# A change to a kernel

A Trainium2 kernel in Tile. Each change is traced through the code before it is run; then its result is given, and at the end why.

## The inputs

From the reference program:

~~~python
D_MODEL = 1024
BATCH = 1
SEQ = 512
DEPTH = 2
DEC_BATCH = 8
DEC_SEQ = 4
PAST_LEN = 2048
PAGE_SIZE = 128
N_HEADS = 16
HEAD_DIM = D_MODEL // N_HEADS
D_FF = 4 * D_MODEL
CONV_WIDTH = 31
N_A = DEPTH // 2
N_B = DEPTH - N_A
Q_BLOCK = 128
LN_EPS = 1e-5
DEEPNORM_ALPHA = (2.0 * DEPTH) ** 0.25
DEEPNORM_BETA = (8.0 * DEPTH) ** -0.25
BIAS_HI = -4.0
BIAS_LO = -9.0
kernel_name = 'yoco_conformer_stickbreaking_decoder_step'
~~~

The reference program's inputs, by name, type and shape:

~~~text
x_prompt: float32 [1, 512, 1024]
x_sample: float32 [8, 4, 1024]
c_prompt: float32 [1, 1024]
c_sample: float32 [8, 1024]
state_conv: float32 [1, 8, 30, 1024]
cache_k: float32 [160, 128, 16, 64]
cache_v: float32 [160, 128, 16, 64]
page_table: int32 [8, 16]
ada_w: float32 [2, 2, 1024, 3072]
ada_b: float32 [2, 2, 3072]
ln_g: float32 [2, 2, 1024]
ln_b: float32 [2, 2, 1024]
mlp_w1: float32 [2, 1024, 4096]
mlp_w2: float32 [2, 4096, 1024]
conv_pw1_w: float32 [1, 1024, 2048]
conv_pw1_b: float32 [1, 2048]
conv_dw_w: float32 [1, 31, 1024]
conv_dw_b: float32 [1, 1024]
conv_ln_g: float32 [1, 1024]
conv_ln_b: float32 [1, 1024]
conv_pw2_w: float32 [1, 1024, 1024]
w_kv: float32 [1024, 2048]
attn_wq: float32 [1, 1024, 1024]
attn_wo: float32 [1, 1024, 1024]
attn_bias: float32 [1, 16]
~~~

## The kernel

This version passes the check below. Parts that the changes do not touch are left out, as marked.

~~~python
import itertools
from contextlib import ExitStack
import concourse.bass as bass
import concourse.tile as tile
from concourse import mybir
from concourse._compat import with_exitstack
F32 = mybir.dt.float32
F32R = mybir.dt.float32r
BF16 = mybir.dt.bfloat16
I32 = mybir.dt.int32
AF = mybir.ActivationFunctionType
ALU = mybir.AluOpType
PSUM = bass.MemoryType.PSUM
DRAM = bass.MemoryType.DRAM
P = 128
D = 1024
KT = 8
T = 512
NS = 8
NQ = 4
ST = NS * NQ
FF = 4096
H = 16
HD = 64
CW = 31
NPG = 16
NPOOL = 160
DEC_COST = 7.0
CLK0 = -20.0
EARLY = 0
SMP_COST = 2.9
LAG = 3
H_CV = 0
H_0A = 0
H_0B = 0
H_1A = 1
A10_LATE = 1
DGB = 4
KTB = 2
STB = 3
LN_PRI = 100
CIN = 0
EIN = 4
CV_COST = 5.0
LN_COST = 16.0
DN_COST = 5.2
ML_COST = 2.6
AT_COST = 16.0
ALPHA = 4.0 ** 0.25
EPS = 1e-5
QSC = 0.125
NEG = -1e30
R_LNG = 12
R_LNB = 16
R_PWB = 20
R_DWB = 22
R_CG = 23
R_CB = 24
R_DW = 25
NR = 56
# ... lines 61 to 104 left out
):
# ... lines 106 to 109 left out
    vec = nc.vector
    dma = nc.sync.dma_start
    pdma = nc.gpsimd.dma_start
    def pool(stack, name, side=None, **kw):
        kw.setdefault("bufs", 1)
        return stack.enter_context(tc.tile_pool(name=name, side=side, **kw))
    base = pool(ctx, "base", "left")
    wp = pool(ctx, "wp", "left")
    pp = pool(ctx, "pp", "left")
    sp = pool(ctx, "sp", "right")
    ps = pool(ctx, "ps", space=PSUM)
    dr = pool(ctx, "dr", space=DRAM)
    done = set()
    def pm(name="pm"):
        return ps.tile([P, 512], F32, tag="pm", bufs=3, name=name)
    def aux(name="aux"):
        return ps.tile([P, 512], F32, tag="aux", bufs=4, name=name)
    def lnp(name):
        return ps.tile([P, 512], F32, tag="ln", bufs=1, name=name)
    def ring(name="ring"):
        return sp.tile([P, 2048], F32, tag="ring", bufs=4, name=name)
    def stmp(shape, name, tag="stmp", bufs=2, dt=F32):
        return sp.tile(shape, dt, tag=tag, bufs=bufs, name=name)
    def tmp(name="tmp"):
        return pp.tile([P, 512], F32, tag="tmp", bufs=4, name=name)
    def vtiles():
        return [pp.tile([P, T], F32, tag="v", bufs=KT, name="v") for _ in range(KT)]
# ... lines 137 to 140 left out
    crow = pl0.tile([32, D], F32, name="crow")
# ... lines 142 to 144 left out
    c1 = base.tile([P, C1_W], F32, name="c1")
# ... lines 146 to 150 left out
    identb = base.tile([P, P], BF16, name="identb")
    causalb = base.tile([P, P], BF16, name="causalb")
    vec.tensor_copy(identb, ident)
    vec.tensor_copy(causalb, c1[:, 224:352])
    ones32 = base.tile([P, 32], F32, name="ones32")
    vec.memset(ones32, 1.0 / D)
    onesm = base.tile([P, P], F32, name="onesm")
    vec.memset(onesm, 1.0)
    meanm = base.tile([P, P], F32, name="meanm")
    vec.memset(meanm, 1.0 / D)
    cmb = base.tile([P, P], F32, name="cmb")
    vec.memset(cmb, 1.0 / 32)
    first_blk = [ring("adaw").rearrange("p (k s c) -> p k s c", k=KT, s=2) for _ in range(4)]
    def ada_load(blk, kt):
        for o in range(2):
            src = ada_w[0, 0, :, o * D + kt * P : o * D + kt * P + P]
            dma(blk[:, :, o, :], src.rearrange("(k p) c -> p k c", p=P))
    ada_load(first_blk[0], 0)
    prow = pl0.tile([64, D], F32, name="prow")
# ... lines 170 to 177 left out
    xs_row = pl0.tile([32, D], F32, name="xs_row")
    pdma(xs_row, x_sample.rearrange("s q d -> (s q) d"))
    csig = pl0.tile([32, D], F32, name="csig")
# ... lines 181 to 184 left out
        for kt in range(1 + hf, 2 + 2 * hf):
            ada_load(first_blk[kt], kt)
    last_act = act(csig, crow, AF.Sigmoid)
    vec.tensor_tensor(csig, csig, crow, op=ALU.mult)
    cT = base.tile([P, KT, 32], F32, name="cT")
    pt = aux("pt_c")
# ... lines 191 to 193 left out
    prm = base.tile([P, NR, KT], F32, name="prm")
    aln = base.tile([P, 8, KT], F32, name="aln")
    def pcol(row, kt):
        return prm[:, row, kt : kt + 1]
    def ada_group(load, bias, name):
# ... lines 199 to 208 left out
        pt = aux("adat_" + name)
# ... lines 210 to 212 left out
        mod = base.tile([P, 16, 9], F32, name="mod_" + name)
# ... lines 214 to 219 left out
    def bias_cols(name, rows):
        b = base.tile([P, 2, KT], F32, name="bc_" + name)
        for i, r in enumerate(rows):
            vec.tensor_copy(b[:, i, :], prm[:, r, :])
        return b
    def ada_a(l, s):
        def load(blk, k):
            dma(blk, ada_w[l, s, k * P : k * P + P, 0 : 2 * D])
        nm = f"A{l}{s}"
        yield from ada_group(load, bias_cols(nm, (l * 6 + s * 3, l * 6 + s * 3 + 1)), nm)
        mod = mods[nm]
        shift, scale = mod[:, 0:8, :], mod[:, 8:16, :]
        a9 = base.tile([P, KT, 9], F32, name="a9_" + nm)
        b9 = base.tile([P, KT, 9], F32, name="b9_" + nm)
# ... lines 234 to 236 left out
        vec.scalar_tensor_tensor(a9, scale, 1.0, g, op0=ALU.add, op1=ALU.mult)
        vec.scalar_tensor_tensor(b9, scale, 1.0, b, op0=ALU.add, op1=ALU.mult)
        vec.tensor_tensor(b9, b9, shift, op=ALU.add)
        mods["ab" + nm] = (a9, b9)
        done.add("ab" + nm)
    def ada_b_(l):
        def load(blk, k):
            dma(blk.rearrange("p (s c) -> p s c", s=2),
                ada_w[l, :, k * P : k * P + P, 2 * D : 3 * D].rearrange("s p c -> p s c"))
        nm = f"B{l}"
        yield from ada_group(load, bias_cols(nm, (l * 6 + 2, l * 6 + 5)), nm)
        mod = mods[nm]
        vec.tensor_scalar_add(mod, mod, 1.0)
        done.add("g" + nm)
    def gate(l, s):
        return mods[f"B{l}"][:, 8 * s : 8 * s + 8, :]
    def wstage(src, k):
        st = wp.tile([P, 2048], F32, tag="stage", bufs=STB, name="stage")
        nc.scalar.dma_start(st.rearrange("p (k c) -> p k c", k=k), src.rearrange("(k p) c -> p k c", p=P))
        return st.rearrange("p (k c) -> p k c", k=k)
    def wsplit(st, c0, cw, wp=wp):
        k = st.shape[1]
        hi = wp.tile([P, k, cw], F32R, tag="whi", bufs=2, name="whi")
        lo = wp.tile([P, k, cw], F32R, tag="wlo", bufs=2, name="wlo")
        nc.scalar.copy(hi, st[:, :, c0 : c0 + cw])
        vec.tensor_tensor(lo, st[:, :, c0 : c0 + cw], hi.bitcast(F32), op=ALU.subtract)
        return hi, lo
    latest = []
    def mm3(out, whi, wlo, xh, xl, start, stop):
        mm(out, whi, xh, start=start, stop=False)
        mm(out, wlo, xh, start=False, stop=False)
        latest[:] = [mm(out, whi, xl, start=False, stop=stop)]
    def order(ins, after):
        tc.add_manual_dep(ins.ins, after.ins.name,
                          mybir.DependencyInfo(mybir.DependencyClass.NoSync, mybir.DependencyReason.DATA), reason="issue order")
        return ins
    def behind(ins):
        return order(ins, latest[0]) if latest else ins
    def split(src, hi, lo, hi_on_act=False):
        if hi_on_act:
            nc.scalar.copy(hi, src)
        else:
            vec.tensor_copy(hi, src)
        vec.tensor_tensor(lo, src, hi.bitcast(F32), op=ALU.subtract)
    def xtiles(tagp="x"):
        hi = [pp.tile([P, T], F32R, tag=tagp + "hi", bufs=KT, name=tagp + "hi") for _ in range(KT)]
        lo = [pp.tile([P, T], F32R, tag=tagp + "lo", bufs=KT, name=tagp + "lo") for _ in range(KT)]
        return hi, lo
    axd = [dr.tile([KT, P, T], F32, name=f"axd{i}") for i in range(2)]
    class Norm:
        def __init__(self, n=4, pl4=None, psum=None):
            self.n, self.psum = n, psum
            self.st = pp.tile([P, 4, KT, 6], F32, tag="bn", bufs=1, name="bn") if n == 4 else pl4.tile(
                [P, n, KT, 6], F32, tag="bn2", bufs=2, name="bn2")
        def add(self, v, k, ts=None, keep=None):
            blocks = range(self.n) if ts is None else range(ts.start // P, ts.stop // P)
            with tc.high_priority(LN_PRI):
                pt = (self.psum or lnp)("lnT")
                for i in blocks:
                    tr(pt[:, i * P : i * P + P], v[:, i * P : i * P + P], ident)
                for i in blocks:
                    vec.bn_stats(self.st[:, i, k, :], pt[:, i * P : i * P + P])
            if keep is not None:
                for i in blocks:
                    nc.scalar.copy(keep[i], pt[:, i * P : i * P + P])
        def aggregate(self, blocks):
            mv = pp.tile([P, 4, 2], F32, tag="mv", bufs=2, name="mv")
            for i in blocks:
                vec.bn_aggr(mv[:, i, :], self.st[:, i].rearrange("p a b -> p (a b)"))
            return mv
        def spread(self, cols, out):
            for i in range(cols.shape[1]):
                dg = pp.tile([P, P], F32, tag="dg", bufs=DGB, name="dg")
                if i % 2:
                    act(dg, ident, AF.Identity, 0.0, cols[:, i : i + 1])
                else:
                    vec.tensor_scalar_mul(dg, ident, cols[:, i : i + 1])
                mm(out[:, i * P : i * P + P], onesm, dg, start=True, stop=True)
        def bands(self, ts):
            b0, b1 = ts.start // P, ts.stop // P
            with tc.high_priority(LN_PRI):
                mv = self.aggregate(range(b0, b1))
                if b1 - b0 == 4:
                    mb, rb = lnp("mb"), pm("rb")
                else:
                    both = (lnp if b0 else pm)("mrb")
                    mb, rb = both[:, 0:256], both[:, 256:512]
                self.spread(mv[:, b0:b1, 0], mb)
                self.spread(rstd_of(mv[:, b0:b1, 1], b1 - b0), rb)
                return mb, rb
    ALL = slice(0, T)
    def parts(halves):
        return (slice(0, 256), slice(256, 512)) if halves else (ALL,)
    def in_turn(chain, ins):
        if chain:
            order(ins, chain[-1])
        chain.append(ins)
    def normed(t, bands, chain):
        mb, rb = bands
        in_turn(chain, vec.tensor_tensor(t, t, mb, op=ALU.subtract))
        in_turn(chain, vec.tensor_tensor(t, t, rb, op=ALU.mult))
    last_rstd = []
    def rstd_of(var, n):
# ... lines 340 to 344 left out
        vec.tensor_scalar(w.bitcast(I32), ve.bitcast(I32), 1, None, op0=ALU.logical_shift_right)
# ... lines 346 to 349 left out
            vec.tensor_tensor(w, w, vh, op=ALU.mult)
            last_rstd[:] = [vec.scalar_tensor_tensor(y, w, 1.5, y, op0=ALU.add, op1=ALU.mult)]
        return y
    def make_h(n, a_col, b_col, nrm=None, halves=False):
        hi, lo = xtiles()
        chain = []
        for ts in parts(halves):
            w = ts.stop - ts.start
            bands = nrm.bands(ts) if nrm else None
            hs = []
            for k in range(KT + LAG):
                if k < KT:
                    t = n[k][:, ts]
                    if bands:
                        normed(t, bands, chain)
                    act(hi[k][:, ts], t, AF.Identity, scale=a_col(k), bias=b_col(k))
                    h = tmp("h")[:, 0:w]
                    latest_act[:] = [act(h, t, AF.Identity, scale=a_col(k), bias=b_col(k))]
                    hs.append(h)
                if k >= LAG:
                    j = k - LAG
                    in_turn(chain, vec.tensor_tensor(lo[j][:, ts], hs[j], hi[j][:, ts].bitcast(F32), op=ALU.subtract))
        return hi, lo
    latest_act = []
    def make_ax(n, i, spill=None):
        for k in range(KT):
            t = n[k] if spill is None else tmp("axs")
            order(act(t, n[k], AF.Identity, scale=aln[:, i, k : k + 1], bias=aln[:, 4 + i, k : k + 1]), latest_act[0])
            if spill is not None:
                pdma(spill[k], t)
    def load_ax(i, k):
        t = tmp("axl")
        pdma(t, axd[i][k])
        return t
    def sbc(col):
        return col.unsqueeze(2).to_broadcast([P, KT, ST])
    def smod(t9):
        return t9[:, :, 0:8].unsqueeze(3).to_broadcast([P, KT, NS, NQ])
    def s4(t):
        return t.rearrange("p k (s q) -> p k s q", q=NQ)
    def sfm(name, tag, bufs=1):
        return sp.tile([P, KT, ST], F32, tag=tag, bufs=bufs, name=name)
    def s_ln(v, psum=aux):
        for step in range(2):
            src = v
            if step:
                src = sfm("ssq", "ssq")
                act(src, v, AF.Square)
            r = stmp([P, ST], "sred", tag="sred")
            vec.tensor_reduce(r, src.rearrange("p k t -> p t k"), axis=mybir.AxisListType.X, op=ALU.add)
            mp = psum("smp")
            mm(mp[:, 0:ST], meanm, r, start=True, stop=True)
            if step == 0:
                vec.tensor_tensor(v, v, mp[:, 0:ST].unsqueeze(1).to_broadcast([P, KT, ST]), op=ALU.subtract)
        y = rstd_of(mp[:, 0:ST], ST)
        vec.tensor_tensor(v, v, y.unsqueeze(1).to_broadcast([P, KT, ST]), op=ALU.mult)
    def s_mod(n, nm):
        a9, b9 = mods["ab" + nm]
        hT = sfm("hT", "hT", 2)
        vec.tensor_tensor(s4(hT), s4(n), smod(a9), op=ALU.mult)
        vec.tensor_tensor(s4(hT), s4(hT), smod(b9), op=ALU.add)
        return hT
    def s_resid(n, i):
        ax = sfm("sax", "sax")
        vec.tensor_tensor(ax, n, sbc(aln[:, i, :]), op=ALU.mult)
        vec.tensor_tensor(ax, ax, sbc(aln[:, 4 + i, :]), op=ALU.add)
        return ax
    def s_post(yT, ax, l, s):
        v = sfm("sv", "sv", 2)
        vec.tensor_tensor(s4(v), s4(yT), smod(gate(l, s)), op=ALU.mult)
        vec.tensor_tensor(v, v, ax, op=ALU.add)
        return v
    def s_dense_k2(hT, nk, src, fin):
        acc = aux("sd_acc")
        n = nk // 2
        for kk in range(n):
            blk = ring("sw")
            dma(blk.rearrange("p (k c) -> p k c", k=2), src(kk))
            for kp in range(2):
                for c in range(2):
                    g = 2 * kp + c
                    mm(acc[32 * g : 32 * g + 32, :], hT[:, kk * 2 + kp, :],
                       blk[:, kp * D + c * 512 : kp * D + c * 512 + 512],
                       start=(kk == 0), stop=(kk == n - 1), tile_position=(0, 32 * g))
            yield SMP_COST
        sb = stmp([P, 512], "sd_sb", tag="s512")
        nc.scalar.copy(sb, acc)
        fin(sb)
        yield 0.1
    def to_fm(sb, name):
        y = aux(name)
        yv = y[:, 0:256].rearrange("p (c t k) -> p c t k", c=2, t=4)
        for t in range(4):
            mm(yv[:, :, t, :], sb[:, t * P : t * P + P], sel2, start=True, stop=True)
        return y[:, 0:256].rearrange("p (k t) -> p k t", k=KT)
    def s_mlp(n, l):
        hT = s_mod(n, f"A{l}1")
        ax = s_resid(n, l * 2)
        s2 = ExitStack()
        h2 = pool(s2, "s2", "right").tile([P, 32, ST], F32, name="h2T")
        for half in range(2):
            acc = aux("w1_acc")
            for k in range(KT):
                blk = ring("sw1")
                dma(blk, mlp_w1[l, k * P : k * P + P, half * 2048 : half * 2048 + 2048])
                for j in range(4):
                    mm(acc[32 * j : 32 * j + 32, :], hT[:, k, :], blk[:, j * 512 : j * 512 + 512],
                       start=(k == 0), stop=(k == KT - 1), tile_position=(0, 32 * j))
                yield SMP_COST
            sb = stmp([P, 512], "w1_sb", tag="s512")
            act(sb, acc, AF.Relu)
            sb2 = stmp([P, 512], "w1_sb2", tag="s512")
            act(sb2, sb, AF.Square)
# ... lines 463 to 467 left out
        res = []
        def fin(sb):
            res.append(s_post(to_fm(sb, "w2_t"), ax, l, 1))
        yield from s_dense_k2(h2, 32, lambda kk: mlp_w2[l, kk * 256 : kk * 256 + 256, :].rearrange("(k p) c -> p k c", p=P), fin)
# ... lines 472 to 475 left out
    a00 = base.tile([P, KT, 9], F32, name="a00")
    b00 = base.tile([P, KT, 9], F32, name="b00")
# ... lines 478 to 495 left out
    def ada_first(kt):
        us = first_mod if kt == 0 else ada_mm(kt)
        vec.tensor_scalar(b00[:, kt, :], us[:, 0:9], pcol(0, kt), None, op0=ALU.add)
        vec.tensor_scalar(a00[:, kt, :], us[:, 32:41], pcol(1, kt), 1.0, op0=ALU.add, op1=ALU.add)
    first_mod = ada_mm(0)
    pt = aux("pt_p")
# ... lines 502 to 510 left out
    wtap = pl.tile([P, KT, 32], F32, name="wtap")
    p0.close()
    utail = pl.tile([P, KT, CW + 1], F32, name="utail")
    vec.memset(utail, 0.0)
    ud = dr.tile([KT, P, T + 32], F32, name="ud")
# ... lines 516 to 519 left out
    ubuf = [plu.tile([P, T], F32, tag="u", bufs=KT, name="u") for _ in range(KT)]
    for k in range(KT):
        pt = pm("xT")
# ... lines 523 to 532 left out
    vec.tensor_tensor(s4(s_h), s4(xsT), smod(a00), op=ALU.mult)
    vec.tensor_tensor(s4(s_h), s4(s_h), smod(b00), op=ALU.add)
# ... lines 535 to 543 left out
    sfull = sl.tile([P, KT, NS, CW + 3], F32, name="sfull")
    su = sfm("su", "su")
    y = vtiles()
    cnrm = Norm()
    raw = {}
    def conv_load(k):
        raw[k] = pld.tile([P, 4, T + 28], F32, tag="ur", bufs=2, name="ur")
        for j in range(4):
            pdma(raw[k][32 * j : 32 * j + 32], ud[k].rearrange("(g c) t -> c g t", g=4)[:, :, j : j + T + 28])
    def conv(k):
        wk = pld.tile([P, 32, 32], F32, tag="wk", bufs=2, name="wk")
        vec.tensor_tensor(wk, sel4.unsqueeze(1).to_broadcast([P, 32, 32]),
                          wtap[:, k, :].unsqueeze(2).to_broadcast([P, 32, 32]), op=ALU.mult)
        for ts in parts(H_CV and k == KT - 1):
# ... lines 558 to 568 left out
        pt = None
# ... lines 570 to 582 left out
    def sconv(c):
        for t in range(NQ):
            prod = stmp([P, 2, NS, CW], "sprod", tag="s512")
            for i in range(2):
                k = 2 * c + i
                vec.tensor_tensor(prod[:, i], sfull[:, k, :, t : t + CW],
                                  prm[:, R_DW : R_DW + CW, k].unsqueeze(1).to_broadcast([P, NS, CW]), op=ALU.mult)
            vec.tensor_reduce(s4(sy)[:, 2 * c : 2 * c + 2, :, t], prod, axis=mybir.AxisListType.X, op=ALU.add)
    def state_out():
        urow = ring("urow")[0:32, 0:D]
        for c in range(2):
            pt = aux("urow")
            for k in range(4):
                tr(pt[0:32, k * P : k * P + P], su[:, c * 4 + k, :], ident)
            vec.tensor_copy(urow[:, c * 512 : c * 512 + 512], pt[0:32, :])
        for s in range(NS):
            dma(new_conv_sample[0, s, CW - 1 - NQ : CW - 1, :], urow[s * NQ : s * NQ + NQ, :])
    early = itertools.chain(ada_b_(0), ada_a(0, 1), *[(ada_b_(1), ada_a(1, 1), ada_a(1, 0))[i] for i in range(EARLY)])
    for c in range(4):
# ... lines 602 to 632 left out
        if c == 0:
# ... lines 634 to 642 left out
            dwr, dwt = [pld.tile([P, D], F32, tag="wk", bufs=2, name=nm) for nm in ("dwr", "dwt")]
# ... lines 644 to 672 left out
    bq = base.tile([P, 8], F32, name="bq")
# ... lines 674 to 681 left out
    nbq = base.tile([P, 2], F32, name="nbq")
    nc.gpsimd.tensor_scalar_mul(nbq, bq[:, 4:6], -1.0)
    ptab = base.tile([1, NS * NPG], I32, name="ptab")
    pdma(ptab, page_table.rearrange("(o s) g -> o (s g)", o=1))
    bias_p = base.tile([P, 2 * H], F32, name="bias_p")
    pdma(bias_p[:, 0:H], attn_bias.to_broadcast([P, H]))
    nc.gpsimd.tensor_scalar_mul(bias_p[:, H:], bias_p[:, 0:H], -1.0)
    def sample():
# ... lines 690 to 695 left out
        vec.tensor_tensor(hT, hT, sy, op=ALU.mult)
# ... lines 697 to 700 left out
        res = []
        def fin(sb):
            res.append(s_post(to_fm(sb, "pw2_t"), s_ax, 0, 0))
        yield from s_dense_k2(hT, KT, lambda kk: conv_pw2_w[0, kk * 256 : kk * 256 + 256, :].rearrange("(k p) c -> p k c", p=P), fin)
# ... lines 705 to 710 left out
        ax = s_resid(n, 1)
# ... lines 712 to 717 left out
        qr = sq.tile([P, D], F32, name="qr")
        def finq(sb):
            part = [sq.tile([P, D], F32, tag="kt", bufs=KTB, name="qp") for _ in range(2)]
            for g in range(4):
                c = g % 2 * 512
                vec.transpose(part[g // 2][0:32, c : c + 512], sb[32 * g : 32 * g + 32, :])
            vec.tensor_tensor(qr[0:32, :], part[0][0:32, :], part[1][0:32, :], op=ALU.add)
            for a in range(1, 4):
                vec.tensor_copy(qr[32 * a : 32 * a + 32, :], qr[0:32, :])
# ... lines 727 to 742 left out
        c2 = sq.tile([P, C2_W], F32, name="c2")
        dma(c2, c2_d)
        kr = [sq.tile([P, 516], F32, tag="fx", bufs=2, name="kr") for _ in range(2)]
        nka = sq.tile([P, 512], F32, tag="z_s", bufs=2, name="nka")
        nkb, nkc = [sq.tile([P, 512], F32, tag="wT", bufs=2, name="nk") for _ in range(2)]
# ... lines 748 to 767 left out
        vec.tensor_tensor(znb, znb, nmask.unsqueeze(1).to_broadcast([P, 4, 32]), op=ALU.add)
        act(sn, znb, AF.Sigmoid)
        act(rn, znb, AF.Sigmoid, scale=-1.0)
# ... lines 771 to 774 left out
        pt = aux("wnT")
        tr(pt[:, 0:P], sn.rearrange("p a b -> p (a b)"), ident)
        vec.tensor_copy(wnT, pt[:, 0:P])
        oT = sp.tile([P, KT, ST], F32, tag="oT", bufs=1, name="oT")
# ... lines 779 to 792 left out
        f0 = nkc[:, 256:512].rearrange("p (s x) -> p s x", x=32)[:, :, 0:4].rearrange("p s (u h) -> p s u h", h=2)
        f0s = sq.tile([P, NS, 2, 2], F32, name="f0s")
        vec.tensor_tensor(f0s, f0, c2[:, 1292:1294].unsqueeze(1).unsqueeze(1).to_broadcast([P, NS, 2, 2]), op=ALU.max)
        f1 = sq.tile([P, NS, 2], F32, name="f1")
# ... lines 797 to 802 left out
        def page(s, i):
            def load():
                return nc.sync.value_load(ptab[0:1, s * NPG + i : s * NPG + i + 1], min_val=0, max_val=NPOOL - 1)
            if len(issued) < 8:
                return bass.ds(load(), 1)
            with tc.issue_after(issued[-8].ins):
                reg = load()
            return bass.ds(reg, 1)
        def dec_keys(s, f, st):
            if f == 0:
                qb = sq.tile([P, 2, 16, 8, NQ], F32, tag="qb", bufs=1, name="qb")
# ... lines 814 to 826 left out
            for u in range(2):
                rv = raw[u].rearrange("p (f c) -> p f c", f=4)
                for hh in range(2):
                    kt = sq.tile([P, 4, 256], F32, tag="kt", bufs=KTB, name="kt")
# ... lines 831 to 839 left out
        def dec_weights(s, st):
            zt = st["zt"]
            sfx, sz = [], []
            tm = sq.tile([P, 2, 4], F32, tag="tm", bufs=1, name="tm")
            for u in range(2):
                z_s = sq.tile([P, 512], F32, tag="z_s", bufs=2, name="z_s")
                act(z_s, zt[u], AF.Sigmoid, scale=QSC, bias=bq[:, 4 + u : 5 + u])
                fx = sq.tile([P, 516], F32, tag="fx", bufs=2, name="fx")
# ... lines 848 to 856 left out
            fm = sq.tile([P, 2, 4], F32, tag="fm", bufs=1, name="fm")
            vec.tensor_tensor(fm, fp[:, 0:8].rearrange("p (u a) -> p u a", u=2), le4.unsqueeze(1).to_broadcast([P, 2, 4]), op=ALU.max)
            fc = sq.tile([P, 2], F32, tag="fc", bufs=2, name="fc")
# ... lines 860 to 863 left out
            for u in range(2):
# ... lines 865 to 868 left out
                w = sq.tile([P, 4, 4, 32], F32, tag="wT", bufs=2, name="wT")
                nc.scalar.copy(w.rearrange("p f a m -> p (f a m)"), pt)
                st["wT"].append(w)
        def dec_values(s, f, st):
# ... lines 873 to 888 left out
            am = sq.tile([P, 512], F32, tag="z_s", bufs=2, name="am")
            vec.tensor_tensor(am, av, bmask, op=ALU.mult)
            for u in range(2):
# ... lines 892 to 895 left out
                vec.tensor_tensor(oT[:, 4 * u : 4 * u + 4, s * 4 : s * 4 + 4], oT[:, 4 * u : 4 * u + 4, s * 4 : s * 4 + 4],
                                  ot[:, 0:16].rearrange("p (k q) -> p k q", q=4), op=ALU.add)
        sts = [{} for _ in range(NS + 1)]
        for s in range(NS + 1):
            for f in range(4):
                if s < NS:
                    dec_keys(s, f, sts[s])
                    yield DEC_COST
                if s > 0:
                    dec_values(s - 1, f, sts[s - 1])
                    yield DEC_COST
            if s < NS:
                dec_weights(s, sts[s])
        s3.close()
        done.add("dec")
        s_state.update(oT=oT, ax=ax)
        if EARLY < 1:
            yield from ada_b_(1)
        if EARLY < 2:
            yield from ada_a(1, 1)
    class shared_sample:
        def __init__(self):
            self.y = sfm("sy1", "ssq")
            self.h2 = [None, None]
            self.acc = [None, None]
        def block(self, st, hT):
            acc = aux("ks")
            for r in range(2):
                for g in range(4):
                    k = 2 * g + r
                    mm(acc[32 * g : 32 * g + 32, 0:256], hT[:, k, :], st[:, k, :], start=(r == 0), stop=(r == 1),
                       tile_position=(0, 32 * g))
            sb = stmp([P, 256], "kssb", tag="s512")
            nc.scalar.copy(sb, acc[:, 0:256])
            us = aux("ksT")
            for i in range(2):
                mm(us[:, i * 32 : i * 32 + 32], sb[:, i * P : i * P + P], sel4, start=True, stop=True)
            return us[:, 0:64].rearrange("p (k t) -> p k t", k=2)
        def wo(self, c, st):
            vec.tensor_copy(self.y[:, 2 * c : 2 * c + 2, :], self.block(st, s_state["oT"]))
        def mid(self):
            n = s_post(self.y, s_state["ax"], 1, 0)
            s_ln(n)
            self.hT = s_mod(n, "A11")
            self.ax = s_resid(n, 2)
        def w1(self, fb, c, st):
            us = self.block(st, self.hT)
            r = stmp([P, 2, ST], "ksr", tag="sred")
            act(r, us, AF.Relu)
            if c == 0:
                self.h2 = stmp([P, 4, ST], "ksh2", tag="ksh2", bufs=1)
            act(self.h2[:, 2 * c : 2 * c + 2, :], r, AF.Square)
        def w2(self, fb, c, st):
            if fb == 0:
                self.acc[c] = aux("ksw2")
            for k in range(4):
                mm(self.acc[c][32 * k : 32 * k + 32, :], self.h2[:, k, :], st[:, k, :], start=(fb == 0), stop=(fb == 7),
                   tile_position=(0, 32 * k))
        def end(self):
            y = sfm("sy2", "ssq")
            for c in range(2):
                sb = stmp([P, 512], "ks2", tag="s512")
                nc.scalar.copy(sb, self.acc[c])
                us = lnp("ks2T")
                for i in range(4):
                    mm(us[:, i * 32 : i * 32 + 32], sb[:, i * P : i * P + P], sel4, start=True, stop=True)
                vec.tensor_copy(y[:, 4 * c : 4 * c + 4, :], us[:, 0:128].rearrange("p (k t) -> p k t", k=4))
            n = s_post(y, self.ax, 1, 1)
            s_ln(n, lnp)
            vec.tensor_tensor(n, n, sbc(prm[:, R_LNG + 3, :]), op=ALU.mult)
# ... lines 966 to 972 left out
            dma(y_sample.rearrange("s q d -> (s q) d"), yrow)
    s_state = {}
    def need(key):
        while key not in done:
            yield None
    def p_tiles(w, xh, xl, nk, ts=ALL):
        out = [pm("pd")[:, 0 : ts.stop - ts.start] for _ in w]
        for k in range(nk):
            for a, (hi, lo) in zip(out, w):
                mm3(a, hi[:, k, :], lo[:, k, :], xh[k][:, ts], xl[k][:, ts], k == 0, k == nk - 1)
        return out
    def p_pair(st, xh, xl, first=None, last=False):
        ws = [wsplit(st, i * P, P) for i in range(2)]
        if first is not None:
            for ts in parts(first):
                for i, a in enumerate(p_tiles(ws, xh, xl, KT, ts)):
                    yield i, a, ts
        else:
            for ts in parts(last):
                for i in range(2):
                    yield i, p_tiles(ws[i : i + 1], xh, xl, KT, ts)[0], ts
    def p_dense_out(w, xh, xl, fin, first=None, last=False, shared=None):
        for c in range(4):
            st = wstage(w[:, c * 256 : c * 256 + 256], KT)
            if shared:
                shared(c, st)
            for i, a, ts in p_pair(st, xh, xl, first if c == 0 else None, last and c == 3):
                fin(2 * c + i, a, ts)
                yield DN_COST * (ts.stop - ts.start) / T
    def p_mlp(hi, lo, v, l, fin, first, last, samp=None, tail=None):
        p2 = ExitStack()
        pl2 = pool(p2, "p2", "left")
        gt = gate(l, 1)
        for fb in range(8):
            h2 = []
            for c in range(2):
                f0 = fb * 512 + c * 256
                st = wstage(mlp_w1[l, :, f0 : f0 + 256], KT)
                if samp:
                    samp.w1(fb, c, st)
                sets = {}
                for i, a, ts in p_pair(st, hi, lo, first if fb == 0 and c == 0 else None):
                    if ts.start == 0:
                        sets[i] = [tmp("relu"), tmp("relu2"), pl2.tile([P, T], F32R, tag="h2h", bufs=4, name="h2h"),
                                   pl2.tile([P, T], F32R, tag="h2l", bufs=4, name="h2l")]
                        h2.append(sets[i][2:])
                    r, r2, h2h, h2l = [t[:, ts] for t in sets[i]]
                    act(r, a, AF.Relu)
                    act(r2, r, AF.Square)
                    split(r2, h2h, h2l, hi_on_act=True)
                    yield 2 * ML_COST * (ts.stop - ts.start) / T
            if fb == 7 and tail:
                yield from tail(v, h2, lambda c: wstage(mlp_w2[l, fb * 512 : fb * 512 + 512, c * 512 : c * 512 + 512], 4))
                break
            for c in range(2):
                st = wstage(mlp_w2[l, fb * 512 : fb * 512 + 512, c * 512 : c * 512 + 512], 4)
                if samp:
                    samp.w2(fb, c, st)
                ws = [wsplit(st, i * 256, 256) for i in range(2)]
                for ts in parts(last and fb == 7 and c):
                    for j in range(4):
                        kt = c * 4 + j
                        cols = slice(j % 2 * P, j % 2 * P + P)
                        w = [t[:, :, cols] for t in ws[j // 2]]
                        a = p_tiles([w], [h[0] for h in h2], [h[1] for h in h2], 4, ts)[0]
                        vec.scalar_tensor_tensor(v[kt][:, ts], a, gt[:, kt, 8:9], v[kt][:, ts], op0=ALU.mult, op1=ALU.add)
                        if fb == 7:
                            fin(v[kt], kt, ts)
                        yield ML_COST * (ts.stop - ts.start) / T
        p2.close()
    def prompt():
# ... lines 1044 to 1049 left out
            for k in range(4):
                tr(pt[0 : CW - 1, k * P : k * P + P], utail[:, c * 4 + k, 0 : CW - 1], ident)
            vec.tensor_copy(crow_[0 : CW - 1, c * 512 : c * 512 + 512], pt[0 : CW - 1, :])
        dma(new_conv_prompt[0, 0], crow_[0 : CW - 1, :])
        chi, clo = xtiles()
        chain = []
        for ts in parts(H_CV):
            bands = cnrm.bands(ts)
            zs = []
            for k in range(KT + LAG + 1):
                if k < KT:
                    t = y[k][:, ts]
                    normed(t, bands, chain)
                    sg = tmp("csg")[:, ts]
                    act(sg, t, AF.Sigmoid, scale=pcol(R_CG, k), bias=pcol(R_CB, k))
                    act(t, t, AF.Identity, scale=pcol(R_CG, k), bias=pcol(R_CB, k))
                    zs.append(sg)
                if LAG <= k < KT + LAG:
                    j = k - LAG
                    in_turn(chain, vec.tensor_tensor(y[j][:, ts], y[j][:, ts], zs[j], op=ALU.mult))
                    nc.scalar.copy(chi[j][:, ts], y[j][:, ts])
                if k > LAG:
                    j = k - LAG - 1
                    in_turn(chain, vec.tensor_tensor(clo[j][:, ts], y[j][:, ts], chi[j][:, ts].bitcast(F32), op=ALU.subtract))
        p1.close()
        done.add("p1")
        yield LN_COST
        yield from need("gB0")
        yield from need("abA01")
        v = vtiles()
        nrm = Norm()
        def resid(l, s, i):
            ax = {}
            def fin(kt, a, ts):
                if ts.start == 0:
                    ax[kt] = load_ax(i, kt)
                vec.scalar_tensor_tensor(v[kt][:, ts], a, gate(l, s)[:, kt, 8:9], ax[kt][:, ts], op0=ALU.mult, op1=ALU.add)
                nrm.add(v[kt], kt, ts)
            return fin
        yield from p_dense_out(conv_pw2_w[0], chi, clo, resid(0, 0, 0), first=H_CV, last=H_0A)
        a9, b9 = mods["abA01"]
        hl = make_h(v, lambda k: a9[:, k, 8:9], lambda k: b9[:, k, 8:9], nrm, H_0A)
        make_ax(v, 0)
        yield LN_COST
        nrm = Norm()
        yield from p_mlp(*hl, v, 0, nrm.add, H_0A, H_0B)
        xhi, xlo = make_h(v, lambda k: pcol(R_LNG + 1, k), lambda k: pcol(R_LNB + 1, k), nrm, H_0B)
        yield LN_COST
        p3 = ExitStack()
        pl3 = pool(p3, "p3", "left")
        make_ax(v, 1, axd[1])
        kd = dr.tile([KT, P, T], F32, name="kd")
        qd = dr.tile([KT, P, T], F32, name="qd")
        vd = dr.tile([T, D], F32, name="vd")
        nk_out = new_k_prompt[0].rearrange("(i p) h d -> p i (h d)", p=P)
        nv_out = new_v_prompt[0].rearrange("(i p) h d -> p i (h d)", p=P)
        vd_v = vd.rearrange("(i p) c -> p i c", p=P)
        kts = {}
        def fink(kt, a, ts):
            if ts.start == 0:
                kts[kt] = tmp("kT")
            t = kts[kt]
            nc.scalar.copy(t[:, ts], a)
            if ts.stop < T:
                return
            pdma(kd[kt], t)
            pt = aux("kn")
            for i in range(4):
                tr(pt[:, i * P : i * P + P], t[:, i * P : i * P + P], ident)
            kn = tmp("kn")
            nc.scalar.copy(kn, pt)
            pdma(nk_out[:, :, kt * P : kt * P + P], kn.rearrange("p (i c) -> p i c", i=4))
        yield from p_dense_out(w_kv[:, 0:D], xhi, xlo, fink, first=H_0B)
        for c in range(4):
            st = wstage(w_kv[:, D + c * 256 : D + c * 256 + 256], KT)
            ws = [wsplit(st[:, 4 * r : 4 * r + 4, :], 0, 256) for r in range(2)]
            for i2 in range(2):
                a = pm("pv")
                for ii in range(2):
                    i = i2 * 2 + ii
                    o = a[:, ii * 256 : ii * 256 + 256]
                    for k in range(KT):
                        whi, wlo = [w[:, k % 4, :] for w in ws[k // 4]]
                        xh, xl = xhi[k][:, i * P : i * P + P], xlo[k][:, i * P : i * P + P]
                        mm(o, xh, whi, start=(k == 0), stop=False)
                        mm(o, xl, whi, start=False, stop=False)
                        mm(o, xh, wlo, start=False, stop=(k == KT - 1))
                t = tmp("vN")
                nc.scalar.copy(t, a)
                tv = t.rearrange("p (i c) -> p i c", i=2)
                pdma(vd_v[:, 2 * i2 : 2 * i2 + 2, c * 256 : c * 256 + 256], tv)
                pdma(nv_out[:, 2 * i2 : 2 * i2 + 2, c * 256 : c * 256 + 256], tv)
                yield DN_COST
        yield from need("abA10")
        a10, b10 = mods["abA10"]
        hi, lo = make_h(v, lambda k: a10[:, k, 8:9], lambda k: b10[:, k, 8:9])
        def finq(kt, a, ts):
            t = tmp("qT")
            nc.scalar.copy(t, a)
            pdma(qd[kt], t)
        yield from p_dense_out(attn_wq[0], hi, lo, finq)
        ohi, olo = xtiles()
        for pr in range(KT):
            qT, kT, vN = [pp.tile([P, T], F32, tag="v", bufs=KT, name=nm) for nm in ("qT", "kTr", "vNr")]
            pdma(qT, qd[pr])
            pdma(kT, kd[pr])
            vN = vN.rearrange("p (i c) -> p i c", i=4)
            pdma(vN, vd_v[:, :, pr * P : pr * P + P])
            oP = aux("oP")
            for i in range(4):
                n = (i + 1) * P
                wts = []
                for hh in range(2):
# ... lines 1163 to 1166 left out
                    if i:
                        mm(z[:, 0 : i * P], qs, kT[r0 : r0 + 64, 0 : i * P], start=True, stop=True)
                    mm(z[:, i * P : n], identb, causalb, start=True, stop=False)
                    mm(z[:, i * P : n], qs, kT[r0 : r0 + 64, i * P : n], start=False, stop=True)
                    s = pl3.tile([P, T], F32, tag="as", bufs=3, name="as")
                    act(s[:, 0:n], z[:, 0:n], AF.Sigmoid, scale=QSC, bias=bias_p[:, h : h + 1])
                    fx = pl3.tile([P, T + 4], F32, tag="afx", bufs=3, name="afx")
                    act(fx[:, 0:n], z[:, 0:n], AF.Sigmoid, scale=-QSC, bias=bias_p[:, H + h : H + h + 1])
                    vec.memset(fx[:, n : n + 1], 1.0)
                    back = fx[:, 0:n][:, ::-1]
# ... lines 1177 to 1181 left out
                    w = pl3.tile([P, T], F32, tag="aw", bufs=2, name="aw")
                    vec.tensor_copy(w[:, 0:n], wt[:, 0:n])
                    wts.append(w)
                for kb in range(i + 1):
                    for hh in range(2):
                        h = 2 * pr + hh
                        mm(oP[hh * 64 : hh * 64 + 64, i * P : i * P + P], vN[:, kb, hh * HD : hh * HD + HD],
                           wts[hh][:, kb * P : kb * P + P], start=(kb == 0), stop=(kb == i), tile_position=(0, hh * 64))
            nc.scalar.copy(ohi[pr], oP)
            vec.tensor_tensor(olo[pr], oP, ohi[pr].bitcast(F32), op=ALU.subtract)
            yield AT_COST
        p3.close()
        yield from need("dec")
        yield from need("gB1")
        yield from need("abA11")
        samp = shared_sample()
        v = vtiles()
        nrm = Norm()
        yield from p_dense_out(attn_wo[0], ohi, olo, resid(1, 0, 1), last=H_1A, shared=samp.wo)
        a9, b9 = mods["abA11"]
        hl = make_h(v, lambda k: a9[:, k, 8:9], lambda k: b9[:, k, 8:9], nrm, H_1A)
        make_ax(v, 2)
        samp.mid()
        nrm = Norm()
        p4 = ExitStack()
        pl4 = pool(p4, "p4", "left")
        gb = pl4.tile([P, 2, D], F32, name="gb")
        pdma(gb[:, 0, :], ln_g[1, 1:2, :].to_broadcast([P, D]))
        pdma(gb[:, 1, :], ln_b[1, 1:2, :].to_broadcast([P, D]))
        def tail(v, h2, stage):
            gt = gate(1, 1)
            ws = []
            for c in range(2):
                st = stage(c)
                samp.w2(7, c, st)
                ws += [wsplit(st, i * 256, 256, pl4 if c else wp) for i in range(2)]
            samp.end()
            yt = [[pp.tile([P, T], F32, tag="xhi", bufs=KT, name="yt") for _ in range(2)] for _ in range(4)]
            for t0 in range(0, T, 256):
                ts = slice(t0, t0 + 256)
                nrm = Norm(2, pl4, aux)
                for kt in range(KT):
                    w = [t[:, :, kt % 2 * P : kt % 2 * P + P] for t in ws[kt // 2]]
                    a = p_tiles([w], [h[0] for h in h2], [h[1] for h in h2], 4, ts)[0]
                    vec.scalar_tensor_tensor(v[kt][:, ts], a[:, 0:256], gt[:, kt, 8:9], v[kt][:, ts], op0=ALU.mult, op1=ALU.add)
                    nrm.add(v[kt][:, ts], kt, None, [yt[t0 // P + i][kt // 4][:, kt % 4 * P : kt % 4 * P + P] for i in range(2)])
                    yield 1.3
                mv = nrm.aggregate(range(2))
                mean = mv[:, 0:2, 0]
                rstd = rstd_of(mv[:, 0:2, 1], 2)
                for i in range(2):
                    for c0 in (0, 512):
                        o = yt[t0 // P + i][c0 // 512]
                        order(vec.scalar_tensor_tensor(o, o, mean[:, i : i + 1], gb[:, 0, c0 : c0 + 512], op0=ALU.subtract,
                                                       op1=ALU.mult), last_rstd[0])
                        vec.scalar_tensor_tensor(o, o, rstd[:, i : i + 1], gb[:, 1, c0 : c0 + 512], op0=ALU.mult, op1=ALU.add)
                        dma(y_prompt[0, t0 + i * P : t0 + i * P + P, c0 : c0 + 512], o)
        yield from p_mlp(*hl, v, 1, None, H_1A, False, samp, tail)
        p4.close()
        done.add("prompt")
    gens = [sample(), prompt()]
    clock = [CLK0, 0.0]
    alive = [True, True]
    while any(alive):
        i = 0 if (alive[0] and (not alive[1] or clock[0] <= clock[1])) else 1
        try:
            cost = next(gens[i])
            if cost is None or cost == 0.0:
                clock[i] = max(clock[i], clock[1 - i] + 0.01) if alive[1 - i] else clock[i]
                if not alive[1 - i] and cost is None:
                    raise RuntimeError("stalled")
            else:
                clock[i] += cost
        except StopIteration:
            alive[i] = False
_INS = ['x_prompt', 'x_sample', 'c_prompt', 'c_sample', 'state_conv', 'cache_k', 'cache_v', 'page_table',
        'ada_w', 'ada_b', 'ln_g', 'ln_b', 'mlp_w1', 'mlp_w2', 'conv_pw1_w', 'conv_pw1_b', 'conv_dw_w',
        'conv_dw_b', 'conv_ln_g', 'conv_ln_b', 'conv_pw2_w', 'w_kv', 'attn_wq', 'attn_wo', 'attn_bias']
_OUTS = [((1, 512, 1024), 'float32'), ((8, 4, 1024), 'float32'), ((1, 1, 30, 1024), 'float32'),
         ((1, 8, 30, 1024), 'float32'), ((1, 512, 16, 64), 'float32'), ((1, 512, 16, 64), 'float32'),
         ((8, 4, 16, 64), 'float32'), ((8, 4, 16, 64), 'float32')]
def kernel(**inputs):
    import numpy as _np
    import concourse.bacc as _bacc
    import concourse.tile as _tile
    from concourse import mybir as _mybir
    from concourse.bass_utils import run_bass_kernel_spmd as _run
    nc = _bacc.Bacc("TRN2", target_bir_lowering=False, num_devices=1)
    arrays, args = {}, []
    given = [(name, _np.ascontiguousarray(inputs[name])) for name in _INS]
    given += [(f"c{i + 1}", c) for i, c in enumerate(shape_consts())]
    for name, a in given:
        arrays[f"in_{name}_dram"] = a
        args.append(nc.dram_tensor(f"in_{name}_dram", a.shape, _mybir.dt.from_np(a.dtype), kind="ExternalInput").ap())
    for i, (shape, dtype) in enumerate(_OUTS):
        dt = _mybir.dt.from_np(_np.dtype(dtype))
        args.append(nc.dram_tensor(f"out_{i}_dram", shape, dt, kind="ExternalOutput").ap())
    with _tile.TileContext(nc, schedule_with_timeline_sim=True) as tc:
        yoco_step_kernel(tc, *args)
    r = _run(nc, [arrays], core_ids=[0])
    return tuple(r.results[0][f"out_{i}_dram"] for i in range(len(_OUTS)))
~~~

## The check

Each version is built for the chip and then run in the instruction-level simulator with its race detector on. The run must end, and the outputs must be finite and agree with the reference within bounds. A version can fail by a data race, a semaphore race, a deadlock, NaN or inf, wrong values, a read of memory that it has not written, or a refusal by the build. The simulator fills memory that was never written with NaN and refuses most reads of bytes that still belong to an earlier tile. Tile gives a tile its slot at its first write; tiles of one tag take their slots in the order in which the code first writes them, while other ready work may be reordered; a deadlock over slots is found when the kernel is built. The race detector takes semaphore waits and drains, with what follows from them, as order. Queue order serves between TensorE's matmuls and transposes, except in the row-tile case below; on another engine it does not order a compute instruction's write after an earlier compute instruction's read, whatever the distance. It also counts as data races, when nothing orders them, two engines on one PSUM bank and 32-partition quadrant, reads included; two matmuls from different row tiles of one tiling mode into one bank and quadrant; and two Pool instructions in which different Q7 cores both read or both write the same 16 partitions, the cores being counted from each operand's start partition. A wait on an engine's compute instruction covers its earlier compute instructions. Most reads of SBUF or PSUM bytes last written under another tensor's name are refused, padding included.

## Change 1, to the kernel above

~~~diff
--- before.py
+++ after.py
@@ -30,6 +30,7 @@
 EARLY = 0
 SMP_COST = 2.9
 LAG = 3
+HLAG = 2
 H_CV = 0
 H_0A = 0
 H_0B = 0
@@ -353,11 +354,11 @@
     def make_h(n, a_col, b_col, nrm=None, halves=False):
         hi, lo = xtiles()
         chain = []
-        for ts in parts(halves):
+        lag = HLAG if halves else LAG
+        def part(ts, bands):
             w = ts.stop - ts.start
-            bands = nrm.bands(ts) if nrm else None
             hs = []
-            for k in range(KT + LAG):
+            for k in range(KT + lag):
                 if k < KT:
                     t = n[k][:, ts]
                     if bands:
@@ -366,15 +367,27 @@
                     h = tmp("h")[:, 0:w]
                     latest_act[:] = [act(h, t, AF.Identity, scale=a_col(k), bias=b_col(k))]
                     hs.append(h)
-                if k >= LAG:
-                    j = k - LAG
+                if k >= lag:
+                    j = k - lag
                     in_turn(chain, vec.tensor_tensor(lo[j][:, ts], hs[j], hi[j][:, ts].bitcast(F32), op=ALU.subtract))
+            latest_sub[:] = chain[-1:]
+        in_parts(halves, nrm, part)
         return hi, lo
+    pending = []
+    def in_parts(halves, nrm, part):
+        first, *rest = parts(halves)
+        part(first, nrm.bands(first) if nrm else None)
+        pending.extend((part, ts, nrm.bands(ts)) for ts in rest)
+    def second_half():
+        while pending:
+            f, ts, bands = pending.pop()
+            f(ts, bands)
     latest_act = []
+    latest_sub = []
     def make_ax(n, i, spill=None):
         for k in range(KT):
             t = n[k] if spill is None else tmp("axs")
-            order(act(t, n[k], AF.Identity, scale=aln[:, i, k : k + 1], bias=aln[:, 4 + i, k : k + 1]), latest_act[0])
+            order(act(t, n[k], AF.Identity, scale=aln[:, i, k : k + 1], bias=aln[:, 4 + i, k : k + 1]), latest_act[-1])
             if spill is not None:
                 pdma(spill[k], t)
     def load_ax(i, k):
@@ -414,9 +427,11 @@
         vec.tensor_tensor(ax, n, sbc(aln[:, i, :]), op=ALU.mult)
         vec.tensor_tensor(ax, ax, sbc(aln[:, 4 + i, :]), op=ALU.add)
         return ax
-    def s_post(yT, ax, l, s):
+    def s_post(yT, ax, l, s, after=None):
         v = sfm("sv", "sv", 2)
-        vec.tensor_tensor(s4(v), s4(yT), smod(gate(l, s)), op=ALU.mult)
+        ins = vec.tensor_tensor(s4(v), s4(yT), smod(gate(l, s)), op=ALU.mult)
+        if after:
+            order(ins, after)
         vec.tensor_tensor(v, v, ax, op=ALU.add)
         return v
     def s_dense_k2(hT, nk, src, fin):
@@ -934,7 +949,7 @@
         def wo(self, c, st):
             vec.tensor_copy(self.y[:, 2 * c : 2 * c + 2, :], self.block(st, s_state["oT"]))
         def mid(self):
-            n = s_post(self.y, s_state["ax"], 1, 0)
+            n = s_post(self.y, s_state["ax"], 1, 0, latest_sub[0])
             s_ln(n)
             self.hT = s_mod(n, "A11")
             self.ax = s_resid(n, 2)
@@ -981,10 +996,12 @@
             for a, (hi, lo) in zip(out, w):
                 mm3(a, hi[:, k, :], lo[:, k, :], xh[k][:, ts], xl[k][:, ts], k == 0, k == nk - 1)
         return out
-    def p_pair(st, xh, xl, first=None, last=False):
-        ws = [wsplit(st, i * P, P) for i in range(2)]
+    def p_pair(st, xh, xl, first=None, last=False, wp=wp):
+        ws = [wsplit(st, i * P, P, wp) for i in range(2)]
         if first is not None:
             for ts in parts(first):
+                if ts.start:
+                    second_half()
                 for i, a in enumerate(p_tiles(ws, xh, xl, KT, ts)):
                     yield i, a, ts
         else:
@@ -999,28 +1016,46 @@
             for i, a, ts in p_pair(st, xh, xl, first if c == 0 else None, last and c == 3):
                 fin(2 * c + i, a, ts)
                 yield DN_COST * (ts.stop - ts.start) / T
-    def p_mlp(hi, lo, v, l, fin, first, last, samp=None, tail=None):
+    def p_mlp(hi, lo, v, l, fin, first, last, samp=None, tail=None, xp=None):
         p2 = ExitStack()
         pl2 = pool(p2, "p2", "left")
         gt = gate(l, 1)
         for fb in range(8):
-            h2 = []
-            for c in range(2):
-                f0 = fb * 512 + c * 256
-                st = wstage(mlp_w1[l, :, f0 : f0 + 256], KT)
-                if samp:
-                    samp.w1(fb, c, st)
-                sets = {}
-                for i, a, ts in p_pair(st, hi, lo, first if fb == 0 and c == 0 else None):
-                    if ts.start == 0:
-                        sets[i] = [tmp("relu"), tmp("relu2"), pl2.tile([P, T], F32R, tag="h2h", bufs=4, name="h2h"),
-                                   pl2.tile([P, T], F32R, tag="h2l", bufs=4, name="h2l")]
-                        h2.append(sets[i][2:])
-                    r, r2, h2h, h2l = [t[:, ts] for t in sets[i]]
-                    act(r, a, AF.Relu)
-                    act(r2, r, AF.Square)
-                    split(r2, h2h, h2l, hi_on_act=True)
-                    yield 2 * ML_COST * (ts.stop - ts.start) / T
+            h2 = [None] * 4
+            def relu(t, a, ts):
+                if ts.start == 0:
+                    h2[t] = [pl2.tile([P, T], F32R, tag=tag, bufs=4, name=tag) for tag in ("h2h", "h2l")]
+                h2h, h2l = [x[:, ts] for x in h2[t]]
+                r, r2 = [tmp(nm)[:, ts] for nm in ("relu", "relu2")]
+                latest_act[:] = [act(r, a, AF.Relu)]
+                act(r2, r, AF.Square)
+                split(r2, h2h, h2l, hi_on_act=True)
+                return 2 * ML_COST * (ts.stop - ts.start) / T
+            f0 = fb * 512
+            if fb == 0 and xp and first:
+                sts = [wstage(mlp_w1[l, :, f0 + c * 256 : f0 + c * 256 + 256], KT) for c in range(2)]
+                ws = [[wsplit(sts[c], i * P, P, wp if c else xp) for i in range(2)] for c in range(2)]
+                for ts in parts(True):
+                    if ts.start:
+                        second_half()
+                    for c in range(2):
+                        for i, a in enumerate(p_tiles(ws[c], hi, lo, KT, ts)):
+                            yield relu(2 * c + i, a, ts)
+                make_ax(v, 2 * l)
+                for c in range(2):
+                    samp.w1(fb, c, sts[c])
+            else:
+                for c in range(2):
+                    st = wstage(mlp_w1[l, :, f0 + c * 256 : f0 + c * 256 + 256], KT)
+                    start = fb == 0 and c == 0
+                    if samp and not start:
+                        samp.w1(fb, c, st)
+                    for i, a, ts in p_pair(st, hi, lo, first if start else None, wp=xp if start and xp else wp):
+                        yield relu(2 * c + i, a, ts)
+                    if start:
+                        make_ax(v, 2 * l)
+                        if samp:
+                            samp.w1(fb, c, st)
             if fb == 7 and tail:
                 yield from tail(v, h2, lambda c: wstage(mlp_w2[l, fb * 512 : fb * 512 + 512, c * 512 : c * 512 + 512], 4))
                 break
@@ -1053,8 +1088,7 @@
         dma(new_conv_prompt[0, 0], crow_[0 : CW - 1, :])
         chi, clo = xtiles()
         chain = []
-        for ts in parts(H_CV):
-            bands = cnrm.bands(ts)
+        def conv_norm(ts, bands):
             zs = []
             for k in range(KT + LAG + 1):
                 if k < KT:
@@ -1071,6 +1105,7 @@
                 if k > LAG:
                     j = k - LAG - 1
                     in_turn(chain, vec.tensor_tensor(clo[j][:, ts], y[j][:, ts], chi[j][:, ts].bitcast(F32), op=ALU.subtract))
+        in_parts(H_CV, cnrm, conv_norm)
         p1.close()
         done.add("p1")
         yield LN_COST
@@ -1089,7 +1124,6 @@
         yield from p_dense_out(conv_pw2_w[0], chi, clo, resid(0, 0, 0), first=H_CV, last=H_0A)
         a9, b9 = mods["abA01"]
         hl = make_h(v, lambda k: a9[:, k, 8:9], lambda k: b9[:, k, 8:9], nrm, H_0A)
-        make_ax(v, 0)
         yield LN_COST
         nrm = Norm()
         yield from p_mlp(*hl, v, 0, nrm.add, H_0A, H_0B)
@@ -1104,21 +1138,17 @@
         nk_out = new_k_prompt[0].rearrange("(i p) h d -> p i (h d)", p=P)
         nv_out = new_v_prompt[0].rearrange("(i p) h d -> p i (h d)", p=P)
         vd_v = vd.rearrange("(i p) c -> p i c", p=P)
-        kts = {}
         def fink(kt, a, ts):
-            if ts.start == 0:
-                kts[kt] = tmp("kT")
-            t = kts[kt]
-            nc.scalar.copy(t[:, ts], a)
-            if ts.stop < T:
-                return
-            pdma(kd[kt], t)
-            pt = aux("kn")
-            for i in range(4):
+            t = tmp("kT")[:, ts]
+            nc.scalar.copy(t, a)
+            pdma(kd[kt][:, ts], t)
+            pt = aux("kn")[:, ts]
+            n = (ts.stop - ts.start) // P
+            for i in range(n):
                 tr(pt[:, i * P : i * P + P], t[:, i * P : i * P + P], ident)
-            kn = tmp("kn")
+            kn = tmp("kn")[:, ts]
             nc.scalar.copy(kn, pt)
-            pdma(nk_out[:, :, kt * P : kt * P + P], kn.rearrange("p (i c) -> p i c", i=4))
+            pdma(nk_out[:, ts.start // P : ts.stop // P, kt * P : kt * P + P], kn.rearrange("p (i c) -> p i c", i=n))
         yield from p_dense_out(w_kv[:, 0:D], xhi, xlo, fink, first=H_0B)
         for c in range(4):
             st = wstage(w_kv[:, D + c * 256 : D + c * 256 + 256], KT)
@@ -1200,7 +1230,6 @@
         yield from p_dense_out(attn_wo[0], ohi, olo, resid(1, 0, 1), last=H_1A, shared=samp.wo)
         a9, b9 = mods["abA11"]
         hl = make_h(v, lambda k: a9[:, k, 8:9], lambda k: b9[:, k, 8:9], nrm, H_1A)
-        make_ax(v, 2)
         samp.mid()
         nrm = Norm()
         p4 = ExitStack()
@@ -1236,7 +1265,7 @@
                                                        op1=ALU.mult), last_rstd[0])
                         vec.scalar_tensor_tensor(o, o, rstd[:, i : i + 1], gb[:, 1, c0 : c0 + 512], op0=ALU.mult, op1=ALU.add)
                         dma(y_prompt[0, t0 + i * P : t0 + i * P + P, c0 : c0 + 512], o)
-        yield from p_mlp(*hl, v, 1, None, H_1A, False, samp, tail)
+        yield from p_mlp(*hl, v, 1, None, H_1A, False, samp, tail, pl4)
         p4.close()
         done.add("prompt")
     gens = [sample(), prompt()]
~~~

### Trace

1. The hunks in order.
   - `HLAG = 2` is added.
   - `make_h`: its body becomes `part(ts, bands)`, and `in_parts` runs the first part and queues the rest in `pending`. `second_half` drains the queue. `latest_sub` is new, and `make_ax` orders after `latest_act[-1]`.
   - `s_post` gains `after`, and `mid` passes `latest_sub[0]`.
   - `p_pair` gains `wp` and calls `second_half()`.
   - `p_mlp` gains `xp`, a `relu` helper, a two-stage branch for fb 0, and its own `make_ax`. Tags touched: tmp, pm, whi/wlo, stage, h2h/h2l.
   - The conv norm goes through `in_parts`.
   - Two `make_ax` calls leave `prompt`.
   - `fink` works on `ts` slices.
   - The last `p_mlp` call passes `pl4`.

2. Which flags are live? `H_CV`, `H_0A` and `H_0B` are 0, and `H_1A` is 1. So `parts` returns `(ALL,)` everywhere except in the layer-1 `make_h`, the last wo group and the layer-1 w1 start. For conv, `first, *rest` gives ALL and an empty rest. `conv_norm(ALL, cnrm.bands(ALL))` then issues the same instructions as before, ahead of `p1.close()`. The a10 call has `nrm` None and halves False, so `nrm.bands` is never reached on None.

3. Layer-1 `make_h`. `part(slice(0,256), bands)` normalises v[k][:, 0:256] and writes hi and lo columns 0:256. Then `nrm.bands(slice(256,512))` runs. Its statistics were collected by `nrm.add` over the un-normalised v during wo, and the first part does not touch blocks 2 and 3 of `st`. The following `nrm = Norm()` shares tag bn with one buffer, but the bands are already traced by then, and the layer-1 call never writes the new tile (`fin` is None and `tail` uses its own Norm). The values hold.

4. Are hi and lo columns 256:512 written before they are read? In `p_mlp`, fb 0, `xp` is pl4 and `first` is 1, so the new branch runs. Trip ts=0:256 reads `xh[k][:, ts]`, already written. Trip ts=256:512 has `ts.start` 256, so `second_half()` pops the single entry and writes the second columns before `p_tiles` reads them. Later w1 blocks read both halves. Nothing is read early.

5. PSUM tag ln has one buffer. The second bands tile is `lnp` ("mrb", `b0` = 2), held from `make_h` until `second_half`. Does any traced code in between first-write another ln tile? That could be a slot cycle, if the last readers of the bands depended on that tile; otherwise its write would only wait. Between them stand `samp.mid()`, whose `s_ln(n)` defaults to `aux`; `Norm()`, which takes no PSUM; the gb DMAs; wstage and wsplit; and two `p_tiles` calls on pm, with the `relu` calls that read their tiles. `samp.end` uses `lnp` only at fb 7. What is printed of the sample generator after "dec" is the ada work, with `aux` in `ada_group` (partly left out). No printed ln user lies in the window.

6. Tag pm has three buffers. The first mrb is last read by the normed ops of part one, traced before any w1 tile. Each (ts, c) trip then takes two tiles: c=0 takes slots 2 and 3, and c=1 reuses the mrb slot and the first released tile. Their readers are the `relu` ops traced immediately after. The second half goes the same way. The accumulation groups sit in separate banks, so no `start` clears a neighbour's bits.

7. Tag tmp has four buffers. In `part` with lag 2, trip k=2 has h0, h1 and h2 live, then the subtraction retires h0, so at most three are live. The last trips k=8 and 9 retire h6 and h7, and j covers 0..7. `relu` takes two tiles, both consumed by the following `split`. The second half's h tiles wait for first-half relu tiles, whose readers need only first-half data. The old code kept one relu pair over both halves; now each half has a new pair that is written and read in the same columns. No cycle, and no unwritten column.

8. Weight tiles: c=0 splits into pl4 and c=1 into wp, two whi and two wlo in each. All four pairs live through both halves and fit. The w2 splits in wp wait for second-half matmuls already traced. In `tail`, pl4 reuses the tag with [P,4,256], 4096 B per partition like [P,8,128], so pl4 does not grow. The two `sts` stages are held until `samp.w1`, and STB is 3, so the pair fits.

9. h2 tiles: `h2 = [None] * 4`, filled at `ts.start == 0` for t = 0, 1, 2, 3 in both branches (2*c+i). The tags have four buffers. The w2 loop and `tail` index h[0] and h[1] as before. `relu` is redefined on each fb and closes over the current h2.

10. Moved `make_ax`. For layer 0 it is `make_ax(v, 0)` after the fb 0, c 0 pair; hi and lo came from v before that, and w2 updates v afterwards. For layer 1 it is `make_ax(v, 2)` after `second_half`, so both halves are normalised before the in-place affine. Calling it earlier would have applied it to raw columns, and it does not do so. The queue edge from the last relu activation goes ACT to ACT, forward in program order. The spill call for index 1 still follows `make_h`.

11. `mid`: `latest_sub[0]` is the last subtraction of part one, on VectorE like the multiply in `s_post`, so the edge is forward. Does `samp.w1` moving later matter? `self.hT` comes from `mid`. c=0 creates the ksh2 tile and c=1 fills columns 2:4, both before `samp.w2(0, ...)` reads it. The data dependencies remain.

12. Write-after-read on v: transposes (PE) and activations (ACT) read v ahead of VectorE writes. These are ordinary tile accesses, for which semaphores are generated. The chain only adds same-engine edges, from part one's last subtraction to part two's first normed op, again forward.

13. `fink` with ts = ALL: n = 4, and the slices equal the full tiles. `kd[kt][:, ts]` and the output range 0:4 match the old addresses. The `p_pair` default `wp=wp` binds the pool at definition, and layer 0 passes `wp` since xp is None. No operand changes engine or memory.

14. Weighing: no fault was found in values, slots or operands. The riskiest new access is the ln-bank bands tile held across `samp.mid` until `second_half`; it is closed by `def s_ln(v, psum=aux)` and by `second_half()` standing before the second `p_tiles`. The residual risk is in left-out lines such as the temporaries of `rstd_of`. The forecast is that the version passes.

Verdict before the run: it passes the check (chance of passing: 88 in 100).

### Result

The version passed the check.

## Why change 1 passed

A near version deadlocked:

~~~text
DeadlockException: Deadlock detected!
Tile whi_12772 (needed by I-12774, InstTensorCopy from kernel.py::262) is waiting for a slot of tag 'whi' (without tag= or offset=, a tile's tag is its name) of pool 'wp' (bufs=2); all of that tag's slots are held by whi_12385, whi_12389.
Tile relu_12509 (needed by I-12513, InstActivation from kernel.py::1031) is waiting for a slot of tag 'tmp' of pool 'pp' (bufs=4); all of that tag's slots are held by relu2_12444, relu2_12452, relu_12443, relu_12451.
Tile pd_12607 (needed by I-12611, InstMatmult from kernel.py::267) is waiting for a slot of tag 'pm' of pool 'ps' (bufs=3); all of that tag's slots are held by pd_12459, pd_12460, pd_12606.
[cut]
~~~

From that version to this one (the hunks that bear on the fault; 5 others are left out):

~~~diff
--- before.py
+++ after.py
@@ -1022,11 +1023,9 @@
         for fb in range(8):
             h2 = [None] * 4
-            sets = {}
             def relu(t, a, ts):
                 if ts.start == 0:
-                    sets[t] = [tmp("relu"), tmp("relu2"), pl2.tile([P, T], F32R, tag="h2h", bufs=4, name="h2h"),
-                               pl2.tile([P, T], F32R, tag="h2l", bufs=4, name="h2l")]
-                    h2[t] = sets[t][2:]
-                r, r2, h2h, h2l = [x[:, ts] for x in sets[t]]
+                    h2[t] = [pl2.tile([P, T], F32R, tag=tag, bufs=4, name=tag) for tag in ("h2h", "h2l")]
+                h2h, h2l = [x[:, ts] for x in h2[t]]
+                r, r2 = [tmp(nm)[:, ts] for nm in ("relu", "relu2")]
                 latest_act[:] = [act(r, a, AF.Relu)]
                 act(r2, r, AF.Square)
~~~

The place most easily broken was tag `tmp` with four slots, because the fb 0 branch now runs four output tiles through columns 0:256 before any of them reaches 256:512. In `relu`, `r, r2 = [tmp(nm)[:, ts] for nm in ("relu", "relu2")]` takes a fresh pair on every call. Its last reader is the `split` in the same call, so each pair is released at once.

The near version created the pair only at `ts.start == 0` and kept it in `sets[t]` for the second half. Two output tiles then filled all four slots, and the message lists exactly `relu_12443`, `relu2_12444`, `relu_12451` and `relu2_12452`. The third output tile's `relu_12509` waited for second-half uses that the code writes after it. The waits for `pd_12607` and `whi_12772` likely follow: with that activation stuck, `pd_12459` and `pd_12460` are not drained, and the second-half matmuls that still need the `whi` tiles never run.

The kernel before the change also kept pairs over both halves, but only for `i` 0 and 1, which is four tiles. It also had both halves of `make_h` written before the first w1 tile. The deciding rule, slots given in code order at first write, comes from the check's text; the message names the tiles that hold the slots.

On a chip. No chip run of this version is shown, and a pass in the simulator leaves that open.

The trace in hindsight. The forecast was right. Step 7 decided it: each half's pair is "both consumed by the following `split`". Strictly, `split` reads only `r2`; `r` is read last by the `AF.Square` activation just before it, in the same call. Another phrase there is loose: "The old code kept one relu pair over both halves" holds for each output tile, but in all it kept `sets[0]` and `sets[1]`, two pairs, all four `tmp` slots. That count shows why four held pairs, eight tiles, could not fit, a danger the trace never stated. Step 14 ranked the `ln` bands tile as riskiest; the printed part of the near message names `tmp`, `pm` and `whi` instead. Step 14 also puts `second_half()` before "the second `p_tiles`"; in the new branch it stands before the third call, after the two that step 5 counts. Step 5 leaned partly on the left-out lines of `ada_group`, and step 14 left the temporaries of `rstd_of` open. The pass settles both for slots in the build and simulator.

To carry over. When a loop is reordered so that every output tile runs its first half before any runs its second, count the scratch tiles kept from one half to the next against the tag's `bufs`, with any new tiles of that tag written in between.
